# A change to a kernel

A Trainium2 kernel in Tile. Each change is traced through the code before it is run; then its result is given, and at the end why.

## The inputs

From the reference program:

~~~python
D_MODEL = 1024
BATCH = 1
SEQ = 256
DEPTH = 2
N_HEADS = 16
HEAD_DIM = D_MODEL // N_HEADS
MOBA_BLOCK = 256
MOBA_TOPK = 3
Q_CHUNK = 32
ROPE_THETA = 10000.0
RWKV_HEAD = 64
RWKV_HEADS = D_MODEL // RWKV_HEAD
DECAY_LORA = 64
AAA_LORA = 64
GATE_LORA = 128
LNX_EPS = 64e-5
D_FF = ((8 * D_MODEL // 3 + 127) // 128) * 128
CONV_WIDTH = 3
N_MIXERS = 2
N_ATTN_LAYERS = (DEPTH + N_MIXERS - 1) // N_MIXERS
N_RWKV_LAYERS = DEPTH // N_MIXERS
RMS_EPS = 1e-6
kernel_name = 'moba_rwkv7_convffn_hybrid'
_first_inputs = setup_inputs
_narrow_inputs = setup_inputs
~~~

The reference program's inputs, by name, type and shape:

~~~text
x: float32 [1, 256, 1024]
norm_mix: float32 [2, 1024]
norm_ffn: float32 [2, 1024]
norm_final: float32 [1024]
attn_w_qkv: float32 [1, 1024, 3072]
attn_w_o: float32 [1, 1024, 1024]
rwkv_mu: float32 [1, 6, 1024]
rwkv_w_rkv: float32 [1, 3, 1024, 1024]
rwkv_w0: float32 [1, 1024]
rwkv_w1: float32 [1, 1024, 64]
rwkv_w2: float32 [1, 64, 1024]
rwkv_a0: float32 [1, 1024]
rwkv_a1: float32 [1, 1024, 64]
rwkv_a2: float32 [1, 64, 1024]
rwkv_g1: float32 [1, 1024, 128]
rwkv_g2: float32 [1, 128, 1024]
rwkv_k_k: float32 [1, 1024]
rwkv_k_a: float32 [1, 1024]
rwkv_r_k: float32 [1, 16, 64]
rwkv_lnx_w: float32 [1, 1024]
rwkv_lnx_b: float32 [1, 1024]
rwkv_w_o: float32 [1, 1024, 1024]
ffn_w_gate: float32 [2, 1024, 2816]
ffn_w_up: float32 [2, 1024, 2816]
ffn_conv_w: float32 [2, 3, 2816]
ffn_conv_b: float32 [2, 2816]
ffn_w_down: float32 [2, 2816, 1024]
~~~

## The kernel

This version passes the check below. Parts that the changes do not touch are left out, as marked.

~~~python
import math
from contextlib import ExitStack, nullcontext
from itertools import chain
import concourse.bass as bass
import concourse.tile as tile
from concourse import mybir
F32 = mybir.dt.float32
F32R = mybir.dt.float32r
I32 = mybir.dt.int32
AF = mybir.ActivationFunctionType
OP = mybir.AluOpType
AX = mybir.AxisListType.X
S, D, H, N, FF = 256, 1024, 16, 64, 2816
KT, FT, C = D // 128, FF // 128, 128
NB = 15
RMS_EPS, LNX_EPS = 1e-6, 64e-5
DEC = math.exp(-0.5)
NEG = -1e30
VEC = {}
_o = 0
for _n, _w in (("mix0", 8), ("mix1", 8), ("ffn0", 8), ("ffn1", 8), ("final", 8), ("mu", 48), ("w0", 8), ("a0", 8),
               ("k_k", 8), ("k_a", 8), ("r_k", 8), ("lnx_w", 8), ("lnx_b", 8), ("cw0", 66), ("cw1", 66),
               ("cb0", 22), ("cb1", 22)):
    VEC[_n] = _o
    _o += _w
NVEC = _o
CON = {}
_o = 0
for _n, _w in (("ident", 128), ("ones", 128), ("mean", 1), ("head", 128), ("sel", 2),
               ("amask", 384), ("lt", 128), ("le", 128), ("cos", 128), ("sin", 128)):
    CON[_n] = _o
    _o += _w
NCON = _o
class Ring:
    def __init__(self, tl, n, width):
        self.tl, self.n, self.w, self.i = tl, n, width, 0
    def next(self):
        i = self.i % self.n
        self.i += 1
        return self.tl[:, i * self.w:(i + 1) * self.w]
def weave(gens, *others):
    gens, others, live = list(gens), list(others), []
    while gens or live or others:
        if gens:
            live.append(gens.pop(0))
        for group in (live, others):
            for g in list(group):
                try:
                    next(g)
                except StopIteration:
                    group.remove(g)
class Trunk:
    def __init__(self, ctx, tc, a):
        self.tc, self.nc, self.a = tc, tc.nc, a
        nc = self.nc
        pool = lambda n, b, **k: ctx.enter_context(tc.tile_pool(name=n, bufs=b, **k))
        self.cst = pool("cst", 1)
        self.rawp = pool("rawp", 4)
        self.wp = pool("wp", 4)
        self.bp = pool("bp", NB)
        self.wk = pool("wk", 2)
        self.psum = pool("psum", 4, space=bass.MemoryType.PSUM)
        self.h = self.cst.tile([128, KT, S], F32, name="h")
        self.con = self.cst.tile([128, NCON], F32, name="con")
        self.vec = self.cst.tile([128, NVEC], F32, name="vec")
        self.eps = self.cst.tile([128, 3], F32, name="eps")
        nc.vector.memset(self.eps[:, 0:1], RMS_EPS)
        nc.vector.memset(self.eps[:, 1:2], LNX_EPS)
    def table(self, func, after):
        self.nc.scalar.activation(self.eps[:, 2:3], after[:, 0:1], func, scale=0.0)
    def b(self, shape, dt=F32, name="b"):
        return self.bp.tile(shape, dt, name=name, tag="b")
    def acc(self, shape):
        return self.psum.tile(shape, F32, name="acc", tag="acc")
    def pt(self, shape):
        return self.psum.tile(shape, F32, name="pt", tag="pt", bufs=2)
    def pu(self, shape):
        return self.psum.tile(shape, F32, name="pu", tag="pu", bufs=2)
    def t1(self, name="t1"):
        return self.wk.tile([128, S], F32, name=name, tag="t1", bufs=4)
    def t2(self, name="t2"):
        return self.wk.tile([128, 2, S], F32, name=name, tag="t2", bufs=3)
    def v(self, name, i):
        o = VEC[name] + i
        return self.vec[:, o:o + 1]
    def c(self, name, lo=0, n=128):
        o = CON[name] + lo
        return self.con[:, o:o + n]
    def raw(self):
        return self.rawp.tile([128, 1024], F32, name="raw")
    def pieces(self, dram, n, own=0, after=False, fine=0):
        for i in range(n):
            raw = self.raw()
            t = (self.b if i >= n - own else self.wp.tile)([128, 2, 1024], F32R, name="whl")
            w = 512 if i < fine else 1024
            for o in range(0, 1024, w):
                r = raw[:, o:o + w]
                with self.tc.issue_after(self.dma.ins) if after else nullcontext():
                    self.dma = self.nc.sync.dma_start(r, dram[i // 2][:, i % 2 * 1024 + o:i % 2 * 1024 + o + w])
                self.split_act(t[:, 0, o:o + w], t[:, 1, o:o + w], r)
            yield t[:, 0], t[:, 1]
    def split_act(self, hi, lo, src):
        return self.nc.scalar.copy(hi, src), self.nc.vector.tensor_sub(lo, src, hi.bitcast(F32))
    def mm3(self, out, lh, ll, rh, rl, start, stop):
        mm = self.nc.tensor.matmul
        mm(out, lhsT=lh, rhs=rh, start=start, stop=False, skip_group_check=True)
        mm(out, lhsT=lh, rhs=rl, start=False, stop=False, skip_group_check=True)
        mm(out, lhsT=ll, rhs=rh, start=False, stop=stop, skip_group_check=True)
    def begin(self, gname, split=True, tok=False):
        self.g, self.tok = gname, tok
        self.ss = self.wk.tile([128, S], F32, name="ss")
        self.xhi = self.xlo = None
        if split:
            self.xhi = self.b([128, KT, S], F32R, "xhi")
            self.xlo = self.b([128, KT, S], F32R, "xlo")
        self.hg = self.b([128, KT, S], name="hg") if gname == "final" else None
    def finish(self, kt):
# ... lines 118 to 129 left out
        else:
            self.s7 = self.wk.tile([128, S], F32, name="s7", bufs=1)
# ... lines 132 to 134 left out
    def rstd_tok(self):
        nc = self.nc
        ps = self.pt([128, 2])
        part = [self.ss] if self.tok else [self.ss, self.s7]
        for t in range(2):
            for i, z in enumerate(part):
                nc.tensor.matmul(ps[:, t:t + 1], lhsT=z[:, t * 128:t * 128 + 128], rhs=self.c("mean", 0, 1),
                                 start=t == i == 0, stop=i == len(part) - 1, skip_group_check=True)
        r = self.wk.tile([128, 2], F32, name="rtok")
        nc.scalar.activation(r, ps, AF.Sqrt, bias=self.eps[:, 0:1])
        nc.vector.reciprocal(r, r)
        return r
    def rstd(self):
        r = self.rstd_tok()
        ps = self.pt([128, S])
        for t in range(2):
            self.nc.tensor.transpose(ps[:, t * 128:t * 128 + 128], r[:, t:t + 1].to_broadcast([128, 128]),
                                     self.c("ident"))
        return ps
    def out_proj(self, w, gname, split=True):
        nc = self.nc
        ps = []
        late = []
        for kt in range(KT):
# ... lines 159 to 185 left out
        self.first = []
        for lo, n in ((0, 1), (1, 1), (2, 2), (4, 2), (6, 2)):
# ... lines 188 to 193 left out
    def attention(self, nxt="ffn0"):
        nc = self.nc
        xhi, xlo = self.xhi, self.xlo
        V = self.b([128, 2, D], name="V")
# ... lines 198 to 201 left out
        wq, first = self.wq, self.first
        qk = {}
        rt = cs = None
        def unit(g, t):
# ... lines 206 to 217 left out
            if rt is None:
                rt = self.rstd_tok()
                self.table(AF.Exp, rt)
                cs = self.wk.tile([128, 2, 2, 64], F32, name="cs", bufs=1)
# ... lines 222 to 245 left out
                    nc.tensor.transpose(tp[:, j], rot[tt][:, j * 128:j * 128 + 128], self.c("ident"))
                nc.scalar.copy(qk[g][:, t, :, tt * 128:tt * 128 + 128], tp)
        def soft(j):
# ... lines 249 to 258 left out
            st = self.wk.tile([128, 4, 2, 2], F32, name="st", bufs=4)
# ... lines 260 to 275 left out
                    nc.tensor.transpose(tp[:, i], p[:, e, i * 128:i * 128 + 128], self.c("ident"))
                hd = 2 * j + e
                nc.scalar.copy(ptb[hd // 5][:, hd % 5], tp.rearrange("p a b -> p (a b)"))
            if j == H // 2 - 1:
                self.table(AF.Sqrt, p[:, 1])
        def mix(kt):
            po = self.pu([128, S])
            for e in range(2):
                hd, o = 2 * kt + e, slice(64 * e, 64 * e + 64)
                vv = slice(hd * 64, hd * 64 + 64)
                p = ptb[hd // 5][:, hd % 5]
                nc.tensor.matmul(po[o], lhsT=V[:, 0, vv], rhs=p[:, :256], start=True, stop=False,
                                 skip_group_check=True)
                nc.tensor.matmul(po[o, 128:], lhsT=V[:, 1, vv], rhs=p[:, 256:], start=False, stop=True,
                                 skip_group_check=True)
            self.split_act(oh[:, kt], ol[:, kt], po)
            return oh[:, kt], ol[:, kt]
        units = chain.from_iterable(unit(g, t) for g, t in ((1, 0), (1, 1), (0, 2), (1, 2)))
        for _ in chain(unit(0, 0), unit(0, 1)):
            pass
        z = []
        def early():
            for _ in range(13):
                yield
            for kt in range(4):
                z.append(mix(kt))
                yield
        oh = self.b([128, KT, S], F32R, "oh")
        ol = self.b([128, KT, S], F32R, "ol")
        weave(chain.from_iterable((soft(j), iter(())) for j in range(H // 2)), units, early())
        wo = self.out_proj(self.pieces(self.a["wo0"], KT, own=4), nxt)
        next(wo)
        for kt in range(KT):
# ... lines 309 to 311 left out
    def ffn(self, l, nxt, split=True, ahead=iter(())):
        nc = self.nc
        xhi, xlo = self.xhi, self.xlo
        rs = self.wk.tile([128, S], F32, name="rs", bufs=1)
# ... lines 316 to 321 left out
        for f in range(FT):
# ... lines 323 to 332 left out
            nc.scalar.activation(t, g[:, 0, 2:], AF.Identity, scale=cw(2), bias=self.v(f"cb{l}", f))
            nc.vector.scalar_tensor_tensor(t, g[:, 0, 1:S + 1], cw(1), t, op0=OP.mult, op1=OP.add)
            nc.vector.scalar_tensor_tensor(t, g[:, 0, 0:S], cw(0), t, op0=OP.mult, op1=OP.add)
            nc.scalar.activation(t, t, AF.Silu)
            nc.vector.tensor_mul(t, t, g[:, 1, 2:])
            self.split_act(hh[f // 8][0][:, f % 8], hh[f // 8][1][:, f % 8], t)
        self.table(AF.Sqrt, t)
        self.begin(nxt, split)
        w = self.pieces(self.a[f"wd{l}"], FT)
        blk = 0
        for fo in range(KT):
            ps = self.acc([128, S])
            for f in range(FT):
                if blk % 8 == 0:
                    hi, lo = next(w)
                    if blk >= 56 and blk % 16 == 8:
                        next(ahead, None)
                k = slice(blk % 8 * 128, blk % 8 * 128 + 128)
                blk += 1
                self.mm3(ps, hi[:, k], lo[:, k], hh[f // 8][0][:, f % 8], hh[f // 8][1][:, f % 8],
                         f == 0, f == FT - 1)
            nc.vector.tensor_add(self.h[:, fo], self.h[:, fo], ps)
            self.finish(fo)
    def keys_ahead(self):
        for w in self.pieces(self.a["wk"], KT, own=KT, after=True):
            self.ahead.append(w)
            yield
    def rwkv(self, nxt="ffn1"):
        nc, a, tc = self.nc, self.a, self.tc
        mm = nc.tensor.matmul
        ident, sel = self.c("ident"), self.c("sel", 0, 2)
        headr = self.wk.tile([128, 128], F32R, name="headr", bufs=1)
        nc.gpsimd.tensor_copy(headr, self.c("head"))
        wk = self.ahead
        l1 = self.b([128, 2, KT, 128], name="l1")
        nc.sync.dma_start(l1[:, 0], a["w1a1"])
        nc.sync.dma_start(l1[:, 1], a["g1"])
        omk = self.wk.tile([128, KT], F32, name="omk", bufs=1)
        nc.vector.tensor_scalar(omk, self.vec[:, VEC["k_a"]:VEC["k_a"] + KT], -1.0, 1.0, op0=OP.mult, op1=OP.add)
        rs = self.rstd()
        self.table(AF.Sigmoid, rs)
        xn = self.b([128, KT, S + 1], name="xn")
        nc.gpsimd.memset(xn[:, :, 0:1], 0.0)
        xx = self.b([128, KT, S], name="xx")
        def mix(dst, n, kt):
            return nc.vector.scalar_tensor_tensor(dst, xx[:, kt], self.v("mu", n * 8 + kt), xn[:, kt, 1:],
                                                  op0=OP.mult, op1=OP.add)
        def hilo():
            return self.b([128, KT, S], F32R, "mhi"), self.b([128, KT, S], F32R, "mlo")
        def mix2(x, n, kt):
            t = self.t1("mx")
            return mix(t, n, kt), *self.split_act(x[0][:, kt], x[1][:, kt], t)
        xk = hilo()
        pk = []
        pwa, pg = self.pt([128, S]), self.pu([128, S])
        l2 = xv = None
        for kt in range(KT):
            with tc.issue_after(first[0].ins) if kt == 1 else nullcontext():
                nc.vector.scalar_tensor_tensor(xn[:, kt, 1:], self.h[:, kt], self.v("mix1", kt), rs,
                                               op0=OP.mult, op1=OP.mult)
            nc.vector.tensor_sub(xx[:, kt], xn[:, kt, :S], xn[:, kt, 1:])
            first = mix2(xk, 2, kt)
            for fo in range(KT):
                if kt == 0 and fo % 2 == 0:
                    pk.append(self.acc([128, 2, S]))
                f = slice(fo * 128, fo * 128 + 128)
                self.mm3(pk[fo // 2][:, fo % 2], wk[kt][0][:, f], wk[kt][1][:, f], xk[0][:, kt], xk[1][:, kt],
                         kt == 0 and fo % 2 == 0, kt == 7)
            for i, n in enumerate((1, 4)):
                t = self.t1("mx")
                mix(t, n, kt)
                o = slice(64 * i, 64 * i + 64)
                mm(pwa[o], lhsT=l1[:, 0, kt, o], rhs=t, start=kt == 0, stop=kt == 7, skip_group_check=True)
            t = self.t1("mx")
            mix(t, 5, kt)
            mm(pg, lhsT=l1[:, 1, kt], rhs=t, start=kt == 0, stop=kt == 7)
            if kt == 0:
                l2 = self.b([128, 2, D], name="l2")
                nc.sync.dma_start(l2[:, 0], a["w2a2"])
                nc.sync.dma_start(l2[:, 1], a["g2"])
                xv = hilo()
            split = mix2(xv, 3, kt)
            if kt == 3:
                cut = split
        wv = self.pieces(a["wv"], KT)
        with tc.issue_after(cut[1].ins), tc.issue_after(cut[2].ins):
            wv0 = [next(wv) for _ in range(4)]
        lt = self.wk.tile([128, S], F32, name="lt", bufs=1)
        nc.scalar.activation(lt[:64], pwa[:64], AF.Tanh)
        nc.scalar.copy(lt[64:], pwa[64:])
        gt = self.wk.tile([128, S], F32, name="gt", bufs=1)
        nc.scalar.activation(gt, pg, AF.Sigmoid)
        KK = self.b([128, KT, S], name="KK")
        for p in range(4):
            nc.vector.tensor_copy(KK[:, 2 * p:2 * p + 2], pk[p])
        A = self.b([128, KT, S], name="A")
        cm = self.b([128, KT, 2, C + 1], name="cm")
        nc.gpsimd.memset(cm[:, :, :, 0:1], 0.0)
        KE = self.b([128, KT, S], name="KE")
        E2 = self.b([128, KT, 2, C], name="E2")
        E1, E2f = cm, E2.rearrange("p k c t -> p k (c t)")
        mid = self.wk.tile([128, KT, 2], F32, name="mid", bufs=1)
        fac = self.wk.tile([128, KT], F32, name="fac", bufs=1)
        for p in range(4):
            j = slice(2 * p, 2 * p + 2)
            pw, pa = self.pt([128, 2, S]), self.pu([128, 2, S])
            for e in range(2):
                fo = 2 * p + e
                f = slice(fo * 128, fo * 128 + 128)
                mm(pw[:, e], lhsT=l2[:64, 0, f], rhs=lt[:64], start=True, stop=True)
                mm(pa[:, e], lhsT=l2[64:, 0, f], rhs=lt[64:], start=True, stop=True)
            for e in range(2):
                fo = 2 * p + e
                sg = self.t1("sg")
                nc.scalar.activation(sg, pw[:, e], AF.Sigmoid, bias=self.v("w0", fo))
                sig = nc.scalar.activation(A[:, fo], pa[:, e], AF.Sigmoid, bias=self.v("a0", fo))
                for c in range(2):
                    nc.vector.tensor_tensor_scan(cm[:, fo, c, 1:], self.c("ones"), sg[:, c * C:c * C + C], 0.0,
                                                 op0=OP.mult, op1=OP.add)
            t = self.t2("ke")
            for e in range(2):
                fo = 2 * p + e
                nc.vector.tensor_scalar(t[:, e], A[:, fo], self.v("k_a", fo), omk[:, fo:fo + 1],
                                        op0=OP.mult, op1=OP.add)
            nc.vector.tensor_mul(KE[:, j], t, KK[:, j])
            nc.vector.tensor_copy(mid[:, j], cm[:, j, :, C // 2])
            nc.vector.tensor_sub(cm[:, j], cm[:, j], mid[:, j, :, None].to_broadcast([128, 2, 2, C + 1]))
        nc.vector.tensor_add(fac, cm[:, :, 0, C], mid[:, :, 1])
        def prod(dst, mask, x, y, q, new):
            ps = [n([128, 4, 128]) for n in new]
            for i in range(4):
                j, t = 2 * q + i // 2, slice(i % 2 * C, i % 2 * C + C)
                for e in range(2):
                    o = slice(64 * e, 64 * e + 64)
                    mm(ps[e][:, i], lhsT=x[o, j, t], rhs=y[o, j, t], start=True, stop=True)
            for e in range(2):
                if mask is None:
                    nc.scalar.copy(dst[e], ps[e])
                else:
                    m = self.c(mask).bitcast(I32)[:, None, :].to_broadcast([128, 4, 128])
                    nc.vector.copy_predicated(dst[e], m, ps[e])
        def at(k, c):
            return k // 4 * 8 + k % 2 * 4 + k // 2 % 2 * 2 + c
        def four(x, q):
            return [x[q // 2][:, i:i + 4] for i in (q % 2 * 8, q % 2 * 8 + 4)]
        def square(zero=True):
            t = [self.b([128, 16, 128], name="sqr") for _ in range(2)]
            if zero:
                for z in t:
                    nc.gpsimd.memset(z, 0.0)
            return t
        TT = square(False)
        Bh, Kt, Kh = A, KK, KE
        rn = self.wk.tile([128, 2, 16], F32, name="rn", bufs=1)
        def sums(dst, x):
            for e in range(2):
                for tt in range(2):
                    mm(dst[:, tt, 2 * e:2 * e + 2], lhsT=x[:, e, tt * 128:tt * 128 + 128], rhs=sel,
                       start=True, stop=True, skip_group_check=True)
        def spread(ps, r):
            for e in range(4):
                for tt in range(2):
                    mm(ps[e % 2 * 64:e % 2 * 64 + 64, e // 2, tt * 128:tt * 128 + 128],
                       lhsT=r[:, tt, e:e + 1].to_broadcast([128, 64]), rhs=ident, start=True, stop=True,
                       skip_group_check=True)
        pn = self.pt([128, 2, 16])
        for p in range(4):
            t = self.t2("sq")
            for e in range(2):
                fo = 2 * p + e
                nc.scalar.activation(t[:, e], KK[:, fo], AF.Square, scale=self.v("k_k", fo))
            sums(pn[:, :, 4 * p:4 * p + 4], t)
        with tc.issue_after(sig.ins):
            rt = nc.scalar.activation(rn, pn, AF.Sqrt)
        nc.vector.tensor_scalar(rn, rn, 1e-12, None, op0=OP.max)
        nc.vector.reciprocal(rn, rn)
        with tc.issue_after(rt.ins):
            for p in range(4):
                j = slice(2 * p, 2 * p + 2)
                nc.scalar.activation(E2[:, j], cm[:, j, :, 1:], AF.Exp, scale=DEC)
                nc.scalar.activation(cm[:, j], cm[:, j], AF.Exp, scale=-DEC)
            nc.scalar.activation(fac, fac, AF.Exp, scale=-DEC)
            self.table(AF.Sqrt, fac)
        def keys(p):
            j = slice(2 * p, 2 * p + 2)
            ps = self.pu([128, 2, S])
            spread(ps, rn[:, :, 4 * p:4 * p + 4])
            yield
            for e in range(2):
                fo = 2 * p + e
                nc.vector.scalar_tensor_tensor(KK[:, fo], KK[:, fo], self.v("k_k", fo), ps[:, e],
                                               op0=OP.mult, op1=OP.mult)
            nc.vector.tensor_mul(A[:, j], A[:, j], E2f[:, j])
            nc.vector.tensor_mul(A[:, j], A[:, j], KK[:, j])
            kk = KK[:, j].rearrange("p k (c t) -> p k c t", c=2)
            nc.vector.tensor_mul(kk, kk, E1[:, j, :, :C])
            yield
            prod(four(TT, p), None, Bh, Kt, p, (self.pt, self.pu))
        weave(keys(p) for p in range(4))
        G = self.b([128, KT, S], name="G")
        for p in range(4):
            ps = self.pu([128, 2, S])
            for e in range(2):
                fo = 2 * p + e
                mm(ps[:, e], lhsT=l2[:, 1, fo * 128:fo * 128 + 128], rhs=gt, start=True, stop=True)
            nc.scalar.copy(G[:, 2 * p:2 * p + 2], ps)
        VB = self.b([128, 2, D], name="VB")
        V = self.b([128, 2, D], name="V")
        for w in range(2):
            ps = [self.acc([128, 512]) for _ in range(2)]
            for kp in range(4):
                hi, lo = wv0.pop(0) if wv0 else next(wv)
                for k2 in range(2):
                    kt = 2 * kp + k2
                    f = slice(k2 * 512, k2 * 512 + 512)
                    for tt in range(2):
                        x = slice(tt * 128, tt * 128 + 128)
                        self.mm3(ps[tt], xv[0][:, kt, x], xv[1][:, kt, x], hi[:, f], lo[:, f], kt == 0, kt == 7)
            for tt in range(2):
                f = slice(w * 512, w * 512 + 512)
                nc.scalar.copy(VB[:, tt, f], ps[tt])
        xr = self.b([128, KT, S], name="xr")
        for kt in range(KT):
            mix(xr[:, kt], 0, kt)
        GX = self.b([128, 2, 32, 32], name="GX")
        tm = self.wp.tile([128, 2, 1024], F32, name="whl")[:, 0]
        X = GX[:, 1]
# ... lines 560 to 562 left out
        for q in range(4):
            r = slice(32 * q, 32 * q + 32)
            nc.scalar.copy(tg[r, :, :16], TT[0][r, :, r].rearrange("p h t -> p t h"))
            nc.vector.tensor_copy(tg[r, :, 16:], TT[1][r, :, r].rearrange("p h t -> p t h"))
        nc.vector.transpose(GX[:, 0], tg)
        for j in range(31):
            n, m = 31 - j, j + 1
            t = tm[:, :n * m].rearrange("p (a b) -> p a b", b=m)
            nc.vector.tensor_mul(t, GX[:, 0, j + 1:, j:j + 1].to_broadcast([128, n, m]),
                                 X[:, j:j + 1, :m].to_broadcast([128, n, m]))
            last = nc.vector.tensor_sub(X[:, j + 1:, :m], X[:, j + 1:, :m], t)
        Rt = self.b([128, KT, 2, C], name="Rt")
        Rtf = Rt.rearrange("p k c t -> p k (c t)")
        nc.gpsimd.memset(Rt[:, :, :, 0:1], 0.0)
        def state():
            PN = self.b([128, 32, 64], name="PN")
            nc.gpsimd.memset(PN, 0.0)
            DT = square()
# ... lines 581 to 584 left out
            for q in range(4):
                r = slice(32 * q, 32 * q + 32)
                nc.scalar.copy(DT[0][r, :, r].rearrange("p h t -> p t h"), td[r, :, :16])
                nc.vector.tensor_copy(DT[1][r, :, r].rearrange("p h t -> p t h"), td[r, :, 16:])
            def corner32(i):
# ... lines 590 to 627 left out
            V = self.b([128, 2, D], name="V")
            for tt in range(2):
                for w in range(2):
                    f = slice(w * 512, w * 512 + 512)
                    v = VB[:, tt, f].rearrange("p (h v) -> p h v", v=64)
                    m = self.wk.tile([128, 8], F32, name="vm")
# ... lines 634 to 642 left out
            XS = self.b([128, 2, D], name="XS")
            def mv(q):
                m = [mt.next().rearrange("p (a b) -> p a b", a=4) for _ in range(2)]
                prod(m, "lt", Kh, Kt, q, (self.pt, self.pu))
                yield
                ps = self.pt([128, 2, 4, 64])
                for k in range(4):
                    hs = slice((4 * q + k) * 64, (4 * q + k) * 64 + 64)
                    for c in range(2):
                        mm(ps[:, c, k], lhsT=m[k % 2][:, k // 2 * 2 + c], rhs=V[:, c, hs], start=True, stop=True)
                nc.scalar.copy(XS[:, :, 256 * q:256 * q + 256], ps.rearrange("p c e v -> p c (e v)"))
            weave(mv(q) for q in range(4))
            BK = self.b([128, 2, D], name="BK")
# ... lines 656 to 661 left out
            U = XS
            S1 = self.wk.tile([128, 8, 64], F32, name="S1", bufs=1)
            def solve(c, q):
                ps = self.pt([128, 8, 64])
                for k in range(8):
                    hd = 8 * q + k
                    mm(ps[:, k], lhsT=DT[q][:, at(k, c)], rhs=XS[:, c, hd * 64:hd * 64 + 64], start=True, stop=True)
                nc.scalar.mul(U[:, c, q * 512:q * 512 + 512], ps.rearrange("p a b -> p (a b)"), -1.0)
            def chunks(q):
# ... lines 671 to 682 left out
                for k in range(8):
                    o, j = slice(k % 2 * 64, k % 2 * 64 + 64), 4 * q + k // 2
                    mm(ps[k % 2][:, k // 2], lhsT=Kt[o, j, C:], rhs=S1[o, j], start=True, stop=True)
                xs = XS[:, 1, q * 512:q * 512 + 512].rearrange("p (j e v) -> p j e v", e=2, v=64)
                for e in range(2):
                    nc.vector.tensor_add(xs[:, :, e], xs[:, :, e], ps[e])
                yield
                solve(1, q)
            weave(chunks(q) for q in range(2))
            for p in range(4):
                ps = self.acc([128, 2, S])
                for e in range(2):
                    raw = self.raw()
                    nc.sync.dma_start(raw, a["wr"][p][:, e * 1024:e * 1024 + 1024])
                    for kt in range(KT):
                        mm(ps[:, e], lhsT=raw[:, kt * 128:kt * 128 + 128], rhs=xr[:, kt], start=kt == 0, stop=kt == 7)
                nc.scalar.copy(Rtf[:, 2 * p:2 * p + 2], ps)
            for p in range(4):
                j = slice(2 * p, 2 * p + 2)
                nc.vector.tensor_mul(Rt[:, j], Rt[:, j], E1[:, j, :, 1:])
            RK = square()
            for q in range(4):
                prod(four(RK, q), "le", Kh, Rtf, q, (self.acc, self.acc))
            VT = self.b([128, KT, S], name="VT")
            bon = VT
            for p in range(4):
                j = slice(2 * p, 2 * p + 2)
                ps = self.acc([128, 2, S])
                for e in range(2):
                    fo = 2 * p + e
                    for tt in range(2):
                        nc.tensor.transpose(ps[:, e, tt * 128:tt * 128 + 128], VB[:, tt, fo * 128:fo * 128 + 128], ident)
                nc.scalar.copy(VT[:, j], ps)
                t = self.t2("rk")
                for e in range(2):
                    fo = 2 * p + e
                    nc.vector.scalar_tensor_tensor(t[:, e], Rtf[:, fo], self.v("r_k", fo), Kh[:, fo],
                                                   op0=OP.mult, op1=OP.mult)
                th, tl = (self.wk.tile([128, 2, S], F32R, name=n, bufs=1) for n in ("rkh", "rkl"))
                self.split_act(th, tl, t)
                ps = self.acc([128, 2, S])
                mm(ps, lhsT=headr, rhs=th, start=True, stop=False)
                mm(ps, lhsT=headr, rhs=tl, start=False, stop=True)
                nc.vector.tensor_mul(bon[:, j], VT[:, j], ps)
                for fo in (2 * p, 2 * p + 1):
                    nc.vector.scalar_tensor_tensor(bon[:, fo], bon[:, fo], self.v("lnx_b", fo), G[:, fo],
                                                   op0=OP.add, op1=OP.mult)
                    nc.scalar.activation(G[:, fo], G[:, fo], AF.Copy, scale=self.v("lnx_w", fo))
            RB = square()
            for q in range(4):
                prod(four(RB, q), "le", Bh, Rtf, q, (self.acc, self.acc))
            py = [self.acc([128, 2, S]) for _ in range(4)]
            def outs(b):
                for jj in range(2):
                    for c in range(2):
                        for e in range(2):
                            j = 2 * b + jj
                            hd = 2 * j + e
                            yield (j, c, slice(64 * e, 64 * e + 64), slice(hd * 64, hd * 64 + 64), at(hd % 8, c),
                                   py[b][64 * e:64 * e + 64, jj, c * C:c * C + C], jj == c == 0)
            for b in range(4):
                for j, c, o, hs, i, y, first in outs(b):
                    mm(y, lhsT=V[:, c, hs], rhs=RK[b // 2][:, i], start=first, stop=False, skip_group_check=True)
            for b in range(4):
                for j, c, o, hs, i, y, first in outs(b):
                    if c:
                        mm(y, lhsT=S1[o, j], rhs=Rtf[o, j, C:], start=False, stop=False, skip_group_check=True)
            wo = self.out_proj(self.pieces(a["wo1"], KT, own=4), nxt)
            next(wo)
            YC = self.b([128, KT, S], name="YC")
            zh, zl = self.b([128, KT, S], F32R, "zh"), self.b([128, KT, S], F32R, "zl")
            def norm(b):
                for j, c, o, hs, i, y, _ in outs(b):
                    mm(y, lhsT=U[:, c, hs], rhs=RB[b // 2][:, i], start=False, stop=True, skip_group_check=True)
                j = slice(2 * b, 2 * b + 2)
                y = YC[:, j]
# ... lines 759 to 764 left out
                rn = self.wk.tile([128, 2, 4], F32, name="rn4")
# ... lines 766 to 779 left out
    def final(self):
        nc = self.nc
        rs = self.rstd()
        for lo, n in ((0, 2), (2, 2), (4, 2), (6, 1), (7, 1)):
            o = self.hg[:, lo:lo + n]
            nc.vector.tensor_mul(o, o, rs[:, None, :].to_broadcast([128, n, S]))
            nc.sync.dma_start(self.a["out"][:, lo:lo + n], o)
def trunk(tc, a):
    with ExitStack() as ctx:
        t = Trunk(ctx, tc, a)
        t.start()
        t.attention()
        t.ahead = []
        t.ffn(0, "mix1", split=False, ahead=t.keys_ahead())
        t.rwkv()
        t.ffn(1, "final", split=False)
        t.final()
def pack(x, norm_mix, norm_ffn, norm_final, attn_w_qkv, attn_w_o, rwkv_mu, rwkv_w_rkv, rwkv_w0, rwkv_w1, rwkv_w2,
         rwkv_a0, rwkv_a1, rwkv_a2, rwkv_g1, rwkv_g2, rwkv_k_k, rwkv_k_a, rwkv_r_k, rwkv_lnx_w, rwkv_lnx_b,
         rwkv_w_o, ffn_w_gate, ffn_w_up, ffn_conv_w, ffn_conv_b, ffn_w_down):
    import numpy as np
    A = np.asarray
    ca = lambda z: np.ascontiguousarray(z)
    col = lambda z: A(z).reshape(-1, 128).T
    kp = lambda w: A(w).reshape(-1, 128, A(w).shape[-1]).transpose(1, 0, 2)
    out = {"x": ca(A(x)[0].T.reshape(KT, 128, S).transpose(1, 0, 2))}
    def stationary(w):
        n = A(w).shape[1] // 128
        return A(w).reshape(-1, 128, n, 128).transpose(2, 1, 0, 3)
    def stream(w):
        t = stationary(w)
        return ca(t.reshape(-1, 2, 128, 1024).transpose(0, 2, 1, 3).reshape(-1, 128, 2048))
    def moving(w):
        n = A(w).shape[1] // 512
        return ca(A(w).reshape(2, 4, 128, n, 512).transpose(3, 0, 2, 1, 4).reshape(2 * n, 128, 2048))
    wq = moving(A(attn_w_qkv)[0]).reshape(3, 2, 2, 128, 2048)
    out["wqkv"] = ca(np.stack([wq[t, g] for t, g in ((0, 0), (1, 0), (0, 1), (1, 1), (2, 0), (2, 1))])
                     .reshape(12, 128, 2048))
    rows = lambda w: ca(A(w).reshape(4, 2, 128, 1024).transpose(0, 2, 1, 3).reshape(4, 128, 2048))
    out["wo0"], out["wo1"] = rows(A(attn_w_o)[0]), rows(A(rwkv_w_o)[0])
    rkv = A(rwkv_w_rkv)[0]
    out["wr"], out["wk"], out["wv"] = stream(rkv[0]), rows(rkv[1]), moving(rkv[2])
    for l in range(2):
        gu = np.stack([stationary(A(ffn_w_gate)[l]), stationary(A(ffn_w_up)[l])], 2)
        out[f"wgu{l}"] = ca(gu.reshape(FT, 128, 2048))
        d = stationary(A(ffn_w_down)[l]).transpose(1, 0, 2, 3).reshape(128, FT // 2, 2048)
        out[f"wd{l}"] = ca(d.transpose(1, 0, 2))
    out["w1a1"] = ca(np.concatenate([kp(A(rwkv_w1)[0]), kp(A(rwkv_a1)[0])], 2))
    out["g1"] = ca(kp(A(rwkv_g1)[0]))
    out["w2a2"] = ca(np.concatenate([A(rwkv_w2)[0], A(rwkv_a2)[0]], 0))
    out["g2"] = ca(A(rwkv_g2)[0])
    cw = lambda l: A(ffn_conv_w)[l].reshape(3, FT, 128).transpose(2, 1, 0).reshape(128, 66)
    mu = A(rwkv_mu)[0].reshape(48, 128).T
    out["vec"] = ca(np.concatenate(
        [col(A(norm_mix)[0]), col(A(norm_mix)[1]), col(A(norm_ffn)[0]), col(A(norm_ffn)[1]), col(norm_final), mu,
         col(A(rwkv_w0)[0]), col(A(rwkv_a0)[0]), col(A(rwkv_k_k)[0]), col(A(rwkv_k_a)[0]), col(A(rwkv_r_k)[0]),
         col(A(rwkv_lnx_w)[0]), col(A(rwkv_lnx_b)[0]), cw(0), cw(1), col(A(ffn_conv_b)[0]), col(A(ffn_conv_b)[1])], 1))
    f = np.float32
    i = np.arange(128)
    head = (i[:, None] // 64 == i[None] // 64).astype(f)
    ident = np.eye(128, dtype=f)
    sel = (i[:, None] // 64 == np.arange(2)[None]).astype(f)
    causal = np.where(i[None] <= i[:, None], 0.0, NEG).astype(f)
    inv = (1.0 / (10000.0 ** (np.arange(0, 64, 2, dtype=f) / f(64)))).astype(f)
    ang = np.arange(S, dtype=f)[:, None] * inv[None]
    cos, sin = np.cos(ang).astype(f), np.sin(ang).astype(f)
    tk = lambda z: z.reshape(2, 128, 64).transpose(1, 0, 2).reshape(128, 128)
    out["con"] = ca(np.concatenate(
        [ident, np.ones((128, 128), f), np.full((128, 1), 1.0 / D, f), head, sel, causal, np.zeros((128, 128), f), causal, (i[:, None] < i[None]).astype(f),
         (i[:, None] <= i[None]).astype(f), tk(np.concatenate([cos, cos], 1)), tk(np.concatenate([-sin, sin], 1))], 1))
    return out
def kernel(**inputs):
    import numpy as np
    import concourse.bacc as bacc
    from concourse.bass_utils import run_bass_kernel_spmd
    arrays = pack(**inputs)
    nc = bacc.Bacc("TRN2", target_bir_lowering=False, num_devices=1)
    a = {n: nc.dram_tensor(n, z.shape, mybir.dt.from_np(z.dtype), kind="ExternalInput").ap()
         for n, z in arrays.items()}
    a["out"] = nc.dram_tensor("out", (128, KT, S), F32, kind="ExternalOutput").ap()
    with tile.TileContext(nc) as tc:
        trunk(tc, a)
    r = run_bass_kernel_spmd(nc, [arrays], core_ids=[0])
    o = np.asarray(r.results[0]["out"])
    return np.ascontiguousarray(o.transpose(2, 1, 0).reshape(1, S, D))
~~~

## The check

Each version is built for the chip and then run in the instruction-level simulator with its race detector on. The run must end, and the outputs must be finite and agree with the reference within bounds. A version can fail by a data race, a semaphore race, a deadlock, NaN or inf, wrong values, a read of memory that it has not written, or a refusal by the build. The simulator fills memory that was never written with NaN and refuses most reads of bytes that still belong to an earlier tile. Tile gives a tile its slot at its first write; tiles of one tag take their slots in the order in which the code first writes them, while other ready work may be reordered; a deadlock over slots is found when the kernel is built.

## Change 1, to the kernel above

~~~diff
--- before.py
+++ after.py
@@ -12,7 +12,7 @@
 AX = mybir.AxisListType.X
 S, D, H, N, FF = 256, 1024, 16, 64, 2816
 KT, FT, C = D // 128, FF // 128, 128
-NB = 15
+NB = 17
 RMS_EPS, LNX_EPS = 1e-6, 64e-5
 DEC = math.exp(-0.5)
 NEG = -1e30
@@ -367,6 +367,10 @@
         l1 = self.b([128, 2, KT, 128], name="l1")
         nc.sync.dma_start(l1[:, 0], a["w1a1"])
         nc.sync.dma_start(l1[:, 1], a["g1"])
+        l1m = self.b([128, KT, 128], name="l1m")
+        for o, n in ((0, 1), (64, 4)):
+            m = self.vec[:, VEC["mu"] + n * 8:VEC["mu"] + n * 8 + 8, None]
+            nc.vector.tensor_mul(l1m[:, :, o:o + 64], l1[:, 0, :, o:o + 64], m.to_broadcast([128, KT, 64]))
         omk = self.wk.tile([128, KT], F32, name="omk", bufs=1)
         nc.vector.tensor_scalar(omk, self.vec[:, VEC["k_a"]:VEC["k_a"] + KT], -1.0, 1.0, op0=OP.mult, op1=OP.add)
         rs = self.rstd()
@@ -382,82 +386,109 @@
         def mix2(x, n, kt):
             t = self.t1("mx")
             return mix(t, n, kt), *self.split_act(x[0][:, kt], x[1][:, kt], t)
+        pwa, pg = self.pt([128, S]), self.pu([128, S])
+        def lora(kt):
+            nc.vector.scalar_tensor_tensor(xn[:, kt, 1:], self.h[:, kt], self.v("mix1", kt), rs,
+                                           op0=OP.mult, op1=OP.mult)
+            nc.vector.tensor_sub(xx[:, kt], xn[:, kt, :S], xn[:, kt, 1:])
+            mm(pwa, lhsT=l1[:, 0, kt], rhs=xn[:, kt, 1:], start=kt == 0, stop=False)
+            t = self.t1("mx")
+            mix(t, 5, kt)
+            mm(pwa, lhsT=l1m[:, kt], rhs=xx[:, kt], start=False, stop=kt == 7)
+            mm(pg, lhsT=l1[:, 1, kt], rhs=t, start=kt == 0, stop=kt == 7)
         xk = hilo()
         pk = []
-        pwa, pg = self.pt([128, S]), self.pu([128, S])
-        l2 = xv = None
-        for kt in range(KT):
-            with tc.issue_after(first[0].ins) if kt == 1 else nullcontext():
-                nc.vector.scalar_tensor_tensor(xn[:, kt, 1:], self.h[:, kt], self.v("mix1", kt), rs,
-                                               op0=OP.mult, op1=OP.mult)
-            nc.vector.tensor_sub(xx[:, kt], xn[:, kt, :S], xn[:, kt, 1:])
-            first = mix2(xk, 2, kt)
-            for fo in range(KT):
-                if kt == 0 and fo % 2 == 0:
-                    pk.append(self.acc([128, 2, S]))
-                f = slice(fo * 128, fo * 128 + 128)
+        def key(fo, kts):
+            f = slice(fo * 128, fo * 128 + 128)
+            for kt in kts:
                 self.mm3(pk[fo // 2][:, fo % 2], wk[kt][0][:, f], wk[kt][1][:, f], xk[0][:, kt], xk[1][:, kt],
                          kt == 0 and fo % 2 == 0, kt == 7)
-            for i, n in enumerate((1, 4)):
-                t = self.t1("mx")
-                mix(t, n, kt)
-                o = slice(64 * i, 64 * i + 64)
-                mm(pwa[o], lhsT=l1[:, 0, kt, o], rhs=t, start=kt == 0, stop=kt == 7, skip_group_check=True)
-            t = self.t1("mx")
-            mix(t, 5, kt)
-            mm(pg, lhsT=l1[:, 1, kt], rhs=t, start=kt == 0, stop=kt == 7)
-            if kt == 0:
-                l2 = self.b([128, 2, D], name="l2")
-                nc.sync.dma_start(l2[:, 0], a["w2a2"])
-                nc.sync.dma_start(l2[:, 1], a["g2"])
-                xv = hilo()
-            split = mix2(xv, 3, kt)
-            if kt == 3:
-                cut = split
-        wv = self.pieces(a["wv"], KT)
-        with tc.issue_after(cut[1].ins), tc.issue_after(cut[2].ins):
-            wv0 = [next(wv) for _ in range(4)]
-        lt = self.wk.tile([128, S], F32, name="lt", bufs=1)
-        nc.scalar.activation(lt[:64], pwa[:64], AF.Tanh)
-        nc.scalar.copy(lt[64:], pwa[64:])
-        gt = self.wk.tile([128, S], F32, name="gt", bufs=1)
-        nc.scalar.activation(gt, pg, AF.Sigmoid)
         KK = self.b([128, KT, S], name="KK")
-        for p in range(4):
-            nc.vector.tensor_copy(KK[:, 2 * p:2 * p + 2], pk[p])
         A = self.b([128, KT, S], name="A")
         cm = self.b([128, KT, 2, C + 1], name="cm")
         nc.gpsimd.memset(cm[:, :, :, 0:1], 0.0)
         KE = self.b([128, KT, S], name="KE")
         E2 = self.b([128, KT, 2, C], name="E2")
         E1, E2f = cm, E2.rearrange("p k c t -> p k (c t)")
+        Bh, Kt, Kh = A, KK, KE
+        xv = hilo()
+        l2 = self.b([128, 2, D], name="l2")
+        nc.sync.dma_start(l2[:, 0], a["w2a2"])
+        nc.sync.dma_start(l2[:, 1], a["g2"])
+        lt = self.wk.tile([128, S], F32, name="lt", bufs=1)
+        gt = self.wk.tile([128, S], F32, name="gt", bufs=1)
         mid = self.wk.tile([128, KT, 2], F32, name="mid", bufs=1)
         fac = self.wk.tile([128, KT], F32, name="fac", bufs=1)
-        for p in range(4):
-            j = slice(2 * p, 2 * p + 2)
+        two = [slice(2 * p, 2 * p + 2) for p in range(4)]
+        def rates(p):
             pw, pa = self.pt([128, 2, S]), self.pu([128, 2, S])
             for e in range(2):
-                fo = 2 * p + e
-                f = slice(fo * 128, fo * 128 + 128)
+                f = slice((2 * p + e) * 128, (2 * p + e) * 128 + 128)
                 mm(pw[:, e], lhsT=l2[:64, 0, f], rhs=lt[:64], start=True, stop=True)
                 mm(pa[:, e], lhsT=l2[64:, 0, f], rhs=lt[64:], start=True, stop=True)
+            sg = [self.t1("sg") for _ in range(2)]
             for e in range(2):
                 fo = 2 * p + e
-                sg = self.t1("sg")
-                nc.scalar.activation(sg, pw[:, e], AF.Sigmoid, bias=self.v("w0", fo))
-                sig = nc.scalar.activation(A[:, fo], pa[:, e], AF.Sigmoid, bias=self.v("a0", fo))
+                nc.scalar.activation(sg[e], pw[:, e], AF.Sigmoid, bias=self.v("w0", fo))
+                nc.scalar.activation(A[:, fo], pa[:, e], AF.Sigmoid, bias=self.v("a0", fo))
+            return sg
+        def decays(p, sg):
+            j = two[p]
+            for e in range(2):
+                fo = 2 * p + e
                 for c in range(2):
-                    nc.vector.tensor_tensor_scan(cm[:, fo, c, 1:], self.c("ones"), sg[:, c * C:c * C + C], 0.0,
+                    nc.vector.tensor_tensor_scan(cm[:, fo, c, 1:], self.c("ones"), sg[e][:, c * C:c * C + C], 0.0,
                                                  op0=OP.mult, op1=OP.add)
-            t = self.t2("ke")
-            for e in range(2):
-                fo = 2 * p + e
-                nc.vector.tensor_scalar(t[:, e], A[:, fo], self.v("k_a", fo), omk[:, fo:fo + 1],
-                                        op0=OP.mult, op1=OP.add)
-            nc.vector.tensor_mul(KE[:, j], t, KK[:, j])
+                nc.scalar.activation(KE[:, fo], A[:, fo], AF.Identity, scale=self.v("k_a", fo),
+                                     bias=omk[:, fo:fo + 1])
             nc.vector.tensor_copy(mid[:, j], cm[:, j, :, C // 2])
             nc.vector.tensor_sub(cm[:, j], cm[:, j], mid[:, j, :, None].to_broadcast([128, 2, 2, C + 1]))
-        nc.vector.tensor_add(fac, cm[:, :, 0, C], mid[:, :, 1])
+            nc.vector.tensor_add(fac[:, j], cm[:, j, 0, C], mid[:, j, 1])
+        def powers(p):
+            j = two[p]
+            nc.scalar.activation(E2[:, j], cm[:, j, :, 1:], AF.Exp, scale=DEC)
+            nc.scalar.activation(cm[:, j], cm[:, j], AF.Exp, scale=-DEC)
+        def rated(p):
+            nc.vector.tensor_mul(A[:, two[p]], A[:, two[p]], E2f[:, two[p]])
+        def sums(dst, x):
+            for e in range(2):
+                for tt in range(2):
+                    mm(dst[:, tt, 2 * e:2 * e + 2], lhsT=x[:, e, tt * 128:tt * 128 + 128], rhs=sel,
+                       start=True, stop=True, skip_group_check=True)
+        def spread(ps, r):
+            for e in range(4):
+                for tt in range(2):
+                    mm(ps[e % 2 * 64:e % 2 * 64 + 64, e // 2, tt * 128:tt * 128 + 128],
+                       lhsT=r[:, tt, e:e + 1].to_broadcast([128, 64]), rhs=ident, start=True, stop=True,
+                       skip_group_check=True)
+        sqs, rns = {}, {}
+        def square_keys(p):
+            nc.scalar.copy(KK[:, two[p]], pk[p])
+            sqs[p] = self.t2("sq")
+            for e in range(2):
+                fo = 2 * p + e
+                nc.scalar.activation(sqs[p][:, e], KK[:, fo], AF.Square, scale=self.v("k_k", fo))
+        def key_norms(p):
+            pn = self.pt([128, 2, 4])
+            sums(pn, sqs[p])
+            rns[p] = self.wk.tile([128, 2, 4], F32, name="rn")
+            nc.scalar.activation(rns[p], pn, AF.Sqrt)
+        def rates_of_keys(p):
+            nc.vector.tensor_mul(KE[:, two[p]], KE[:, two[p]], KK[:, two[p]])
+        def inverse_norms(p):
+            nc.vector.tensor_scalar(rns[p], rns[p], 1e-12, None, op0=OP.max)
+            nc.vector.reciprocal(rns[p], rns[p])
+        def directions(p):
+            j = two[p]
+            ps = self.pu([128, 2, S])
+            spread(ps, rns[p])
+            for e in range(2):
+                fo = 2 * p + e
+                nc.vector.scalar_tensor_tensor(KK[:, fo], KK[:, fo], self.v("k_k", fo), ps[:, e],
+                                               op0=OP.mult, op1=OP.mult)
+            nc.vector.tensor_mul(A[:, j], A[:, j], KK[:, j])
+            kk = KK[:, j].rearrange("p k (c t) -> p k c t", c=2)
+            nc.vector.tensor_mul(kk, kk, E1[:, j, :, :C])
         def prod(dst, mask, x, y, q, new):
             ps = [n([128, 4, 128]) for n in new]
             for i in range(4):
@@ -482,53 +513,109 @@
                     nc.gpsimd.memset(z, 0.0)
             return t
         TT = square(False)
-        Bh, Kt, Kh = A, KK, KE
-        rn = self.wk.tile([128, 2, 16], F32, name="rn", bufs=1)
-        def sums(dst, x):
-            for e in range(2):
+        VB = self.b([128, 2, D], name="VB")
+        vps = {}
+        def values(i):
+            w, kp = i // 4, i % 4
+            if kp == 0:
+                vps[w] = [self.acc([128, 512]) for _ in range(2)]
+            hi, lo = wvs[i]
+            for k2 in range(2):
+                kt = 2 * kp + k2
+                f = slice(k2 * 512, k2 * 512 + 512)
                 for tt in range(2):
-                    mm(dst[:, tt, 2 * e:2 * e + 2], lhsT=x[:, e, tt * 128:tt * 128 + 128], rhs=sel,
-                       start=True, stop=True, skip_group_check=True)
-        def spread(ps, r):
-            for e in range(4):
+                    x = slice(tt * 128, tt * 128 + 128)
+                    self.mm3(vps[w][tt], xv[0][:, kt, x], xv[1][:, kt, x], hi[:, f], lo[:, f], kt == 0, kt == 7)
+            if kp == 3:
                 for tt in range(2):
-                    mm(ps[e % 2 * 64:e % 2 * 64 + 64, e // 2, tt * 128:tt * 128 + 128],
-                       lhsT=r[:, tt, e:e + 1].to_broadcast([128, 64]), rhs=ident, start=True, stop=True,
-                       skip_group_check=True)
-        pn = self.pt([128, 2, 16])
-        for p in range(4):
-            t = self.t2("sq")
-            for e in range(2):
-                fo = 2 * p + e
-                nc.scalar.activation(t[:, e], KK[:, fo], AF.Square, scale=self.v("k_k", fo))
-            sums(pn[:, :, 4 * p:4 * p + 4], t)
-        with tc.issue_after(sig.ins):
-            rt = nc.scalar.activation(rn, pn, AF.Sqrt)
-        nc.vector.tensor_scalar(rn, rn, 1e-12, None, op0=OP.max)
-        nc.vector.reciprocal(rn, rn)
-        with tc.issue_after(rt.ins):
+                    nc.scalar.copy(VB[:, tt, w * 512:w * 512 + 512], vps[w][tt])
+        def half(kt):
+            if kt == 0:
+                pk.extend(self.acc([128, 2, S]) for _ in range(4))
+            for fo in range(KT):
+                key(fo, (kt,))
+        wv, wvs = self.pieces(a["wv"], KT), []
+        rest = range(4, KT)
+        def order():
+            for kt in range(7):
+                lora(kt)
+            mix2(xk, 2, 0)
+            lora(7)
+            half(0)
+            nc.scalar.activation(lt[:64], pwa[:64], AF.Tanh)
+            nc.scalar.copy(lt[64:], pwa[64:])
+            nc.scalar.activation(gt, pg, AF.Sigmoid)
+            mix2(xk, 2, 1)
+            s0 = rates(0)
+            half(1)
+            mix2(xk, 2, 2)
+            decays(0, s0)
+            s1 = rates(1)
+            half(2)
+            mix2(xk, 2, 3)
+            decays(1, s1)
+            s2 = rates(2)
+            half(3)
+            mix2(xk, 2, 4)
+            mix2(xk, 2, 5)
+            mix2(xk, 2, 6)
+            mix2(xk, 2, 7)
+            decays(2, s2)
+            s3 = rates(3)
+            decays(3, s3)
+            self.table(AF.Exp, A[:, 7])
             for p in range(4):
-                j = slice(2 * p, 2 * p + 2)
-                nc.scalar.activation(E2[:, j], cm[:, j, :, 1:], AF.Exp, scale=DEC)
-                nc.scalar.activation(cm[:, j], cm[:, j], AF.Exp, scale=-DEC)
+                powers(p)
             nc.scalar.activation(fac, fac, AF.Exp, scale=-DEC)
             self.table(AF.Sqrt, fac)
-        def keys(p):
-            j = slice(2 * p, 2 * p + 2)
-            ps = self.pu([128, 2, S])
-            spread(ps, rn[:, :, 4 * p:4 * p + 4])
-            yield
-            for e in range(2):
-                fo = 2 * p + e
-                nc.vector.scalar_tensor_tensor(KK[:, fo], KK[:, fo], self.v("k_k", fo), ps[:, e],
-                                               op0=OP.mult, op1=OP.mult)
-            nc.vector.tensor_mul(A[:, j], A[:, j], E2f[:, j])
-            nc.vector.tensor_mul(A[:, j], A[:, j], KK[:, j])
-            kk = KK[:, j].rearrange("p k (c t) -> p k c t", c=2)
-            nc.vector.tensor_mul(kk, kk, E1[:, j, :, :C])
-            yield
-            prod(four(TT, p), None, Bh, Kt, p, (self.pt, self.pu))
-        weave(keys(p) for p in range(4))
+            for kt in range(4):
+                mix2(xv, 3, kt)
+            wvs.append(next(wv))
+            for p in range(4):
+                rated(p)
+            key(0, rest)
+            key(1, rest)
+            square_keys(0)
+            key(2, rest)
+            mix2(xv, 3, 4)
+            rates_of_keys(0)
+            key_norms(0)
+            mix2(xv, 3, 5)
+            inverse_norms(0)
+            key(3, rest)
+            square_keys(1)
+            directions(0)
+            key(4, rest)
+            rates_of_keys(1)
+            key_norms(1)
+            mix2(xv, 3, 6)
+            inverse_norms(1)
+            prod(four(TT, 0), None, Bh, Kt, 0, (self.pt, self.pu))
+            key(5, rest)
+            square_keys(2)
+            directions(1)
+            key(6, rest)
+            rates_of_keys(2)
+            key_norms(2)
+            mix2(xv, 3, 7)
+            inverse_norms(2)
+            prod(four(TT, 1), None, Bh, Kt, 1, (self.pt, self.pu))
+            key(7, rest)
+            square_keys(3)
+            directions(2)
+            wvs.append(next(wv))
+            values(0)
+            rates_of_keys(3)
+            key_norms(3)
+            inverse_norms(3)
+            prod(four(TT, 2), None, Bh, Kt, 2, (self.pt, self.pu))
+            directions(3)
+            wvs.append(next(wv))
+            values(1)
+            wvs.append(next(wv))
+            prod(four(TT, 3), None, Bh, Kt, 3, (self.pt, self.pu))
+        with tc.manual_schedule(engines={mybir.EngineType.PE, mybir.EngineType.DVE, mybir.EngineType.Activation}):
+            order()
         G = self.b([128, KT, S], name="G")
         for p in range(4):
             ps = self.pu([128, 2, S])
@@ -536,21 +623,10 @@
                 fo = 2 * p + e
                 mm(ps[:, e], lhsT=l2[:, 1, fo * 128:fo * 128 + 128], rhs=gt, start=True, stop=True)
             nc.scalar.copy(G[:, 2 * p:2 * p + 2], ps)
-        VB = self.b([128, 2, D], name="VB")
-        V = self.b([128, 2, D], name="V")
-        for w in range(2):
-            ps = [self.acc([128, 512]) for _ in range(2)]
-            for kp in range(4):
-                hi, lo = wv0.pop(0) if wv0 else next(wv)
-                for k2 in range(2):
-                    kt = 2 * kp + k2
-                    f = slice(k2 * 512, k2 * 512 + 512)
-                    for tt in range(2):
-                        x = slice(tt * 128, tt * 128 + 128)
-                        self.mm3(ps[tt], xv[0][:, kt, x], xv[1][:, kt, x], hi[:, f], lo[:, f], kt == 0, kt == 7)
-            for tt in range(2):
-                f = slice(w * 512, w * 512 + 512)
-                nc.scalar.copy(VB[:, tt, f], ps[tt])
+        for i in range(2, KT):
+            if i > 3:
+                wvs.append(next(wv))
+            values(i)
         xr = self.b([128, KT, S], name="xr")
         for kt in range(KT):
             mix(xr[:, kt], 0, kt)
@@ -718,7 +794,7 @@
                     fo = 2 * p + e
                     nc.vector.scalar_tensor_tensor(t[:, e], Rtf[:, fo], self.v("r_k", fo), Kh[:, fo],
                                                    op0=OP.mult, op1=OP.mult)
-                th, tl = (self.wk.tile([128, 2, S], F32R, name=n, bufs=1) for n in ("rkh", "rkl"))
+                th, tl = (self.wk.tile([128, 2, S], F32R, name=n, tag="t2", bufs=3) for n in ("rkh", "rkl"))
                 self.split_act(th, tl, t)
                 ps = self.acc([128, 2, S])
                 mm(ps, lhsT=headr, rhs=th, start=True, stop=False)
@@ -853,7 +929,7 @@
     import concourse.bacc as bacc
     from concourse.bass_utils import run_bass_kernel_spmd
     arrays = pack(**inputs)
-    nc = bacc.Bacc("TRN2", target_bir_lowering=False, num_devices=1)
+    nc = bacc.Bacc("TRN2", target_bir_lowering=False, num_devices=1, dynamic_dma_scratch_size=2048)
     a = {n: nc.dram_tensor(n, z.shape, mybir.dt.from_np(z.dtype), kind="ExternalInput").ap()
          for n, z in arrays.items()}
     a["out"] = nc.dram_tensor("out", (128, KT, S), F32, kind="ExternalOutput").ap()
~~~

### Trace

1. The hunks in diff order.
 - `NB` goes from 15 to 17 (tag "b").
 - New "b" tile `l1m`, filled by two DVE multiplies from `l1` and `mu`.
 - `lora`, `key`, `rates`, `decays`, `powers`, `rated`, `square_keys`, `key_norms`, `rates_of_keys`, `inverse_norms` and `directions` replace the straight loops. They touch pt/pu/acc banks, t1, t2 and "rn" [128,2,4] with two slots.
 - `values`, `half` and `order()` are new, with PE, DVE and Activation under `manual_schedule`. Old `issue_after` edges go, and so does an outer `V` that was never written.
 - The value loop becomes `for i in range(2, KT)`.
 - `th, tl` move from two single-slot tags to tag t2, bufs=3.
 - `dynamic_dma_scratch_size=2048`.

2. Space: does SBUF still fit? The largest printed "b" tile is `cm`, 8*2*129*4 = 8256 B. Two more slots add 16512 B. `rkh` and `rkl` give back 4096 B. "rn" goes from 128 B to 64 B. Net growth is 12352 B. The Trainium skill gives a 16 KiB DMA scratch, and the change leaves 2 KiB of it, which frees 14336 B. Growth is 1984 B below what is freed, and the earlier version fitted. No DMA in the printed lines is issued from gpsimd, so the smaller ring has no user there.

3. `l1m`: `self.vec[:, ..., None]` is [128,8,1], broadcast to [128,8,64]. It uses n=1 for columns 0-63 and n=4 for 64-127. `w1a1` packs w1 then a1, and the old loop used mixes (1, 4) in the same order. Then l1ᵀxn + (mu·l1)ᵀxx equals l1ᵀ(xn + mu·xx). Both halves are written before `lora(0)`, and all 128 rows of `pwa` receive both terms. Same result up to rounding.

4. `pwa` flags: start is true only on the `l1[:, 0, kt]` matmul at kt=0. The `l1m` one at kt=7 has stop. `pg` lies in a pu bank and `pwa` in a pt bank, so neither start clears the other's bits. `rs` is also a pt tile: `rs` and `pwa` fill both pt slots through `lora(7)`. The next pt first write is in `rates(0)`, after `rs` has its last reader and after the Tanh and copy that read `pwa`. No pt wait points forward.

5. `pk` accumulation: `half(0)` issues start on even fo only. Odd fo finds its bits cleared and overwrites, as the PSUM page of the Trainium skill describes. `half(1)` to `half(3)` add kt 1-3, and `key(fo, rest)` adds kt 4-7. Each kt enters once per fo. `mix2(xk, 2, kt)` precedes `half(kt)` for 0-3, and kt 4-7 are mixed before `key(0, rest)`. `square_keys(p)` follows keys 2p and 2p+1: after key(1), key(3), key(5), key(7). All eight sums are complete when copied.

6. Is there a "b" slot cycle, given that three engines follow code order? First writes: eight `wk`, `l1`, `l1m`, `xn`, `cm` and `l2` (13), then `xx` (14), then the `xk` pair (16). That is at most 17, with the hh tiles of ffn already past their last reader.
 After `lora(7)`, `l1` and `l1m` go: 14. `half(0)` frees `wk[0]` and `A` enters: 14. `half(1)` frees `wk[1]` and `KE` enters: 14.
 After `half(3)`, four wk + xn, xx, cm, l2, xk pair + A, KE = 12. `E2` makes 13, the `xv` pair 15, `KK` 16.

7. The tight point is `prod(four(TT, 0), ...)`, which comes before `key(5, rest)` while `wk[4..7]` and the xk pair are still needed. Does it ask for two slots? `four` returns `x[q // 2]` slices, so q=0 and q=1 touch `TT[0]` only: 16+1 = 17, exactly NB. This treats `E2` as live, since readers of it may lie in unprinted lines. `TT[1]` is first written at q=2, after `key(7, rest)` has freed six. `VB` enters at `values(3)`. Counted after `order()`: xn, xx, cm, l2, A, KE, E2, xv pair, KK, two TT = 12, then G 13, VB 14, with xv and l2 leaving before later squares. No cycle in this tag.

8. t1, 4 slots: `s2 = rates(2)` holds two sg tiles across `half(3)` and four `mix2` calls before `decays(2)`. Would the third mx tile need a held slot? Each mx tile dies after its own `split_act`, and slots come from a free pool, so mx 4,5 and then 6,7 alternate in the two free ones. In `s0` and `s1` only one mx lies between. `rates(3)` comes after `decays(2)`.

9. acc, 4 slots: `values(0)` needs two, and all four `pk` are copied by then (`square_keys(3)` precedes it). `vps[1]` takes two more after that. pt and pu in `rates`, `key_norms`, `directions` and `prod` are each drained by instructions that follow at once in code order. "rn": `key_norms(3)` follows `directions(2)`, so at most one other is pending.

10. Value order of `KE`, `A`, `KK`. `decays` sets KE = A·k_a + omk from unscaled A, the same as the old tensor_scalar. `rated` comes after every `decays` and after `powers`. `rates_of_keys(p)` must read raw KK, and it precedes `directions(p)` for p=0,1,2,3. `directions` multiplies A by KK before KK is scaled by E1, as before. `prod(p)` follows `directions(p)` in all four cases.

11. `fac[:, j]` reads `cm[:, j, 0, C]` after the subtraction and `mid[:, j, 1]`, both [128,2], before `powers` overwrites cm. It matches the old whole-tile form. `self.table(AF.Exp, A[:, 7])` reads A[:,7], finished in `rates(3)`.

12. Norms: `sums(pn, sqs[p])` fills columns 2e..2e+1 for both tt, all eight that Sqrt reads. `spread` indexes e 0..3, the old `4p:4p+4` window. The Vector op reads just one PSUM input, `ps[:, e]`. Legal.

13. Values: `next(wv)` is called four times in `order()`, each before its `values`. `values(0)` and `values(1)` run there, 2 and 3 use stored pieces, and 4-7 fetch first. wp holds 4: pieces 0-3 fit, and piece 4 reuses the slot of piece 0. xv kt 0-7 are all mixed before `values(0)`.

14. `th`, `tl` and `t` take exactly three t2 slots. The next trip's `t` waits only for `split_act` to read the old one. `lt`, `gt` and `l2` are written before `rates(0)` and before the G loop. Removed `sig`, `rt`, `cut` have no printed reader; attention's `rt` is its own. Lines 560-562, 581-584, 590-627 and 656-661 are left out and unchanged by the diff.

15. Forecast: no fault follows from the printed lines. The riskiest new access is the first write of `TT[0]` with 16 tiles live, closed by `x[q // 2]` in `four` and `NB = 17`. Remaining doubt lies in how the builder treats `manual_schedule` and the scratch argument. The version is expected to pass.

Verdict before the run: it passes the check (chance of passing: 84 in 100).

### Result

The version passed the check.

## Why change 1 passed

A near version deadlocked:

~~~text
DeadlockException: Deadlock detected!
Tile raw_4170 (needed by I-4172, InstDMACopy from kernel.py::99) is waiting for a slot of tag 'raw' (without tag= or offset=, a tile's tag is its name) of pool 'rawp' (bufs=4); all of that tag's slots are held by raw_3808, raw_4038, raw_4092, raw_4109.
Tile mlo_3485 (needed by I-3558, InstTensorTensor from kernel.py::103) is waiting for a slot of tag 'b' of pool 'bp' (bufs=15); all of that tag's slots are held by cm_3488, l1_3459, l1m_3462, l2_3494, mhi_3484, whl_2960, whl_3028, whl_3096, whl_3159, whl_3227, whl_3295, whl_3358, whl_3426, xn_3479, xx_3481.
[cut]
~~~

From that version to this one:

~~~diff
--- before.py
+++ after.py
@@ -13,5 +13,5 @@
 S, D, H, N, FF = 256, 1024, 16, 64, 2816
 KT, FT, C = D // 128, FF // 128, 128
-NB = 15
+NB = 17
 RMS_EPS, LNX_EPS = 1e-6, 64e-5
 DEC = math.exp(-0.5)
@@ -795,5 +795,5 @@
                     nc.vector.scalar_tensor_tensor(t[:, e], Rtf[:, fo], self.v("r_k", fo), Kh[:, fo],
                                                    op0=OP.mult, op1=OP.mult)
-                th, tl = (self.wk.tile([128, 2, S], F32R, name=n, bufs=1) for n in ("rkh", "rkl"))
+                th, tl = (self.wk.tile([128, 2, S], F32R, name=n, tag="t2", bufs=3) for n in ("rkh", "rkl"))
                 self.split_act(th, tl, t)
                 ps = self.acc([128, 2, S])
@@ -930,5 +930,5 @@
     from concourse.bass_utils import run_bass_kernel_spmd
     arrays = pack(**inputs)
-    nc = bacc.Bacc("TRN2", target_bir_lowering=False, num_devices=1)
+    nc = bacc.Bacc("TRN2", target_bir_lowering=False, num_devices=1, dynamic_dma_scratch_size=2048)
     a = {n: nc.dram_tensor(n, z.shape, mybir.dt.from_np(z.dtype), kind="ExternalInput").ap()
          for n, z in arrays.items()}
~~~

The risk is a cycle over slots of tag `b`, because `manual_schedule` holds PE, DVE and Activation to code order. `mix2(xk, 2, 0)` is written before `lora(7)`, the last reader of `l1` and `l1m`. At that `mix2` the live tiles are eight `wk`, `l1`, `l1m`, `xn`, `cm`, `l2`, `xx` and the `xk` pair: 16. `NB = 17` holds them.

With `NB = 15`, the message shows that cycle. `mlo_3485` waits while the slots are held by eight `whl`, `cm`, `l1`, `l1m`, `l2`, `mhi`, `xn` and `xx`, which is 15. The waiting `InstTensorTensor` is likely the `tensor_sub` of `split_act`. The DVE work of `lora(7)` stands behind it, so `l1` and `l1m` are not released. The wait on `raw_4170` is likely a consequence.

Later, `TT[0]` is first written before `key(5, rest)`. Four `wk`, `xn`, `xx`, `cm`, `l2`, the `xk` pair, `A`, `KE`, `E2`, the `xv` pair, `KK` and `TT[0]` make 17 if `E2` still lives; a count of 16 is not run.

The `th, tl` and `dynamic_dma_scratch_size=2048` hunks likely pay for the two slots of 8256 B. The rule of order and slot comes from the check's text, the holders from the message.

On a chip. No chip run of this version is shown, and a pass in the simulator leaves that open.

The trace in hindsight. The forecast was right. Steps 6 and 7 decided it: step 6 counts 16 at the `xk` pair, where the near version stopped with 15, and step 7 counts 17 at `TT[0]`. Step 2 recounts: 16512 - 4096 - 64 = 12352 B against 14336 B freed. It took the scratch argument as bytes per partition, a guess that the pass agrees with but does not measure. Step 7 kept `E2` live because of left-out lines, the cautious choice. The result settles the doubt of step 15 for build and simulator: `manual_schedule` and the scratch argument are accepted. Step 15 named `TT[0]` as the riskiest write; the near version broke earlier, at `mlo`, a place step 6 had already closed.

To carry over. When a change fixes the engines to code order, count the live tiles of each shared tag at every first write against `bufs`, above all where a new tile is written before the last reader of an old one. Then add up the bytes that the extra slots need.
